# A change to a kernel

A Trainium2 kernel in Tile. Each change is traced through the code before it is run; then its result is given, and at the end why.

## The inputs

From the reference program:

~~~python
D_MODEL = 1024
BATCH = 1
SEQ = 256
DEPTH = 2
D_FF = 2816
FFN_RES = 0.5
EPS = 1e-6
SSM_HEADS = 16
SSM_HEAD_DIM = 64
SSM_D = SSM_HEADS * SSM_HEAD_DIM
SSM_GROUPS = 4
SSM_STATE = 128
SSM_CONV = 4
SSM_CHUNK = 128
SSM_XBC = SSM_D + 2 * SSM_GROUPS * SSM_STATE
MLA_HEADS = 8
MLA_Q_RANK = 384
MLA_KV_RANK = 256
MLA_NOPE = 64
MLA_ROPE = 32
MLA_QK = MLA_NOPE + MLA_ROPE
MLA_V = 64
ROPE_THETA = 10000.0
SWA_Q_HEADS = 8
SWA_KV_HEADS = 2
SWA_HD = 64
SWA_WINDOW = 128
GLA_HEADS = 4
GLA_DK = 64
GLA_DV = 128
GLA_RANK = 16
GLA_TAU = 16.0
GLA_CHUNK = 64
Q_BLOCK = 128
IN_EVEN = SSM_D + SSM_XBC + SSM_HEADS + MLA_Q_RANK + MLA_KV_RANK + MLA_ROPE
OUT_EVEN = SSM_D + MLA_HEADS * MLA_V
IN_ODD = (SWA_Q_HEADS * SWA_HD + 2 * SWA_KV_HEADS * SWA_HD
          + 2 * GLA_HEADS * GLA_DK + GLA_HEADS * GLA_DV + GLA_RANK + GLA_HEADS * GLA_DV)
OUT_ODD = SWA_Q_HEADS * SWA_HD + GLA_HEADS * GLA_DV
N_EVEN = (DEPTH + 1) // 2
N_ODD = DEPTH // 2
_first_inputs = setup_inputs
~~~

The reference program's inputs, by name, type and shape:

~~~text
x: float32 [1, 256, 1024]
positions: int32 [1, 256]
pre_norm: float32 [2, 1024]
pre_w_gate: float32 [2, 1024, 2816]
pre_w_up: float32 [2, 1024, 2816]
pre_w_down: float32 [2, 2816, 1024]
mix_norm: float32 [2, 1024]
post_norm: float32 [2, 1024]
post_w_gate: float32 [2, 1024, 2816]
post_w_up: float32 [2, 1024, 2816]
post_w_down: float32 [2, 2816, 1024]
e_w_in: float32 [1, 1024, 3760]
e_conv_w: float32 [1, 4, 2048]
e_conv_b: float32 [1, 2048]
e_dt_bias: float32 [1, 16]
e_a_log: float32 [1, 16]
e_d_skip: float32 [1, 16]
e_ssm_norm: float32 [1, 1024]
e_q_a_norm: float32 [1, 384]
e_w_q_b: float32 [1, 384, 768]
e_kv_a_norm: float32 [1, 256]
e_w_kv_b: float32 [1, 256, 1024]
e_q_norm: float32 [1, 96]
e_k_norm: float32 [1, 96]
e_w_out: float32 [1, 1536, 1024]
o_w_in: float32 [1, 1024, 2320]
o_q_norm: float32 [1, 64]
o_k_norm: float32 [1, 64]
o_sinks: float32 [1, 8]
o_w_gate_b: float32 [1, 16, 256]
o_gate_bias: float32 [1, 256]
o_gla_norm: float32 [1, 128]
o_w_out: float32 [1, 1024, 1024]
~~~

## The kernel

This version passes the check below. Parts that the changes do not touch are left out, as marked.

~~~python
import numpy as np
import concourse.bass as bass
import concourse.tile as tile
from concourse import mybir
dt = mybir.dt
F32 = dt.float32
F32R = dt.float32r
BF16 = dt.bfloat16
I32 = dt.int32
AF = mybir.ActivationFunctionType
ALU = mybir.AluOpType
X = mybir.AxisListType.X
P = 128
S = 256
D = 1024
KT = D // P
FF = 2816
NF = FF // P
G0 = 4
LAG = 6
TURN = 8
EPS = 1e-6
BIG = 1e30
TWO_PI = 2.0 * np.pi
# ... lines 25 to 30 stand in the diff
               ("k_rope", 32), ("inv", 16), ("swa_q", 64), ("swa_k", 64), ("sinks", 8), ("gla", 128)):
    ROW[_n] = slice(_c, _c + _w)
    _c += _w
ROW_N = _c
SQ = {n: slice(i * P, (i + 1) * P) for i, n in enumerate(("ident", "u", "u64"))}
def two_pi_parts():
    parts, rest = [], TWO_PI
    for _ in range(3):
        m, e = np.frexp(rest)
        p = float(np.ldexp(np.floor(m * 4096), e - 12))
        parts.append(p)
        rest -= p
    return parts + [rest]
class Stream:
    def __init__(self, nc, pool, flat, raw_bufs, bufs):
        self.nc, self.pool, self.flat = nc, pool, flat
        self.raw_bufs, self.bufs = raw_bufs, bufs
        self.off = 0
        self.n = 0
    def load(self, widths):
        nc = self.nc
        res = []
        for i, x in enumerate(widths):
            raw = self.pool.tile([P, x], F32, tag="raw", name=f"raw{self.n}_{i}", bufs=self.raw_bufs)
            nc.sync.dma_start(out=raw, in_=self.flat[self.off:self.off + P * x].rearrange("(p w) -> p w", w=x))
# ... lines 56 to 62 stand in the diff
        return res
class Net:
    def __init__(self, tc, edge, big, sb, wp, ps, args):
        self.tc, self.nc = tc, tc.nc
        self.edge, self.big, self.sb, self.ps, self.args = edge, big, sb, ps, args
        self.st = Stream(self.nc, wp, args["w"], 4, 8)
        self.k = 0
# ... lines 70 to 72 left out
    def blk(self, shape, name, dtype=F32, grp="b"):
        size = int(np.prod(shape[1:])) * 4
        tag, bufs = next((t, n) for t, m, n in self.POOLS[grp] if size <= m)
        return self.big.tile(shape, dtype, tag=tag, name=f"{name}_{self.uid()}", bufs=bufs)
    def small(self, shape, name, dtype=F32, bufs=1):
        return self.sb.tile(shape, dtype, tag="s_" + name, name=f"{name}_{self.uid()}", bufs=bufs)
    def bank(self, shape, name):
        return self.ps.tile(shape, F32, tag="ps", name=f"p_{name}_{self.uid()}", bufs=4)
    def sbank(self, shape, name, grp="b"):
        return self.ps.tile(shape, F32, tag="p" + grp, name=f"m_{name}_{self.uid()}", bufs=2)
    tbank = sbank
    def transpose(self, out, in_):
        k = in_.shape[0]
        return self.nc.tensor.transpose(out, in_, self.ident[:k, :k])
    def order(self, later, earlier):
        self.tc.add_manual_dep(later.ins, earlier.ins.name,
                               mybir.DependencyInfo(mybir.DependencyClass.NoSync, mybir.DependencyReason.DATA), reason="order")
    def in_turn(self, run):
        for a, b in zip(run, run[1:]):
            self.order(b, a)
    POOLS = {"a": (("a4", 4096, 9),), "b": (("b1", 1024, 2), ("b2", 2048, 4), ("b4", 4096, 13))}
    def constants(self):
        nc, a = self.nc, self.args
        self.sq = self.sb.tile([P, 3 * P], F32, tag="sq", name="sq", bufs=1)
        nc.gpsimd.dma_start(out=self.sq, in_=a["sq"])
# ... lines 98 to 103 stand in the diff
        nc.gpsimd.dma_start(out=self.row, in_=a["row"].partition_broadcast(P))
        self.conv = self.small([P, 16, 5], "conv")
        nc.gpsimd.dma_start(out=self.conv, in_=a["conv"])
        kq = self.small([96, 2], "kq")
        nc.gpsimd.dma_start(out=kq, in_=a["kq"])
        self.wg = self.small([17, 256], "wg")
        nc.gpsimd.dma_start(out=self.wg, in_=a["wg"])
# ... lines 111 to 119 left out
        nc.scalar.copy(out=self.identb, in_=self.ident)
# ... lines 121 to 123 left out
        after = out_[:, 0]
# ... lines 125 to 136 left out
    def rope_tables(self):
# ... lines 138 to 149 left out
        for _ in range(2):
# ... lines 151 to 165 left out
        for nm, row in (("q", "q_rope"), ("k", "k_rope")):
            g = self.row[:, ROW[row]]
            cg = self.small([P, 2, 2, 16], "cg" + nm)
            sg = self.small([P, 2, 2, 16], "sg" + nm)
# ... lines 170 to 180 left out
    def split(self, hi, lo, src):
        self.nc.scalar.copy(out=hi, in_=src)
        self.nc.vector.tensor_tensor(out=lo, in0=src, in1=hi.bitcast(F32), op=ALU.subtract)
    def power(self, out, in_):
        self.pow = self.nc.gpsimd.tensor_tensor(out=out, in0=in_, in1=self.mhalf[:, :in_.shape[1]], op=ALU.pow)
# ... lines 186 to 188 left out
    def hk(hT, k):
        return hT[k // 2][:, k % 2, 0, :], hT[k // 2][:, k % 2, 1, :]
    def norm(self, x, t, g, hT):
        nc = self.nc
        ss = self.small([P, 4], "ss", bufs=2)
        junk = self.small([P, 512], "junk")
        for h in range(2):
            nc.scalar.activation(out=junk, in_=x[:, h * 512:(h + 1) * 512], func=AF.Square, scale=1.0 / 32,
                                 accum_out=ss[:, h:h + 1])
# ... lines 198 to 201 left out
        for h in range(2):
# ... lines 203 to 205 left out
            for j in range(4):
                last = self.transpose(tp[:, j, :], h_[:, h * 512 + j * P:h * 512 + (j + 1) * P])
# ... lines 208 to 213 left out
    def mm_tok(self, out, at, ks, t, w, first, last):
        mm = self.nc.tensor.matmul
        c = slice(t * P, (t + 1) * P)
        for i, k in enumerate(ks):
# ... lines 218 to 220 left out
            mm(out, ah, wh, start=first and i == 0, stop=False)
            mm(out, al, wh, start=False, stop=False)
            mm(out, ah, wl, start=False, stop=last and i == len(ks) - 1)
    def in_tok(self, out, hT, t, w, n, per):
        for s, (hi, lo) in enumerate(w):
            ww = [(hi[:, j * n:(j + 1) * n], lo[:, j * n:(j + 1) * n]) for j in range(per)]
            self.mm_tok(out, lambda k: self.hk(hT, k), range(per * s, per * s + per), t, ww, s == 0, s == len(w) - 1)
    def in_ch(self, out, hT, w):
        mm = self.nc.tensor.matmul
        hi, lo = w
        for k in range(KT):
            cs = slice(k * P, (k + 1) * P)
            xh, xl = self.hk(hT, k)
# ... lines 234 to 246 stand in the diff
        acc = [[self.bank([P, 512], "acc") for _ in range(2)] for _ in range(2)]
        def step(k, w, t, halves=(0, 1)):
            ah, al = at(k, t)
            for h in halves:
                s = slice(h * 512, (h + 1) * 512)
                o = acc[t][h]
                first = nc.tensor.matmul(o, ah, w[0][:, s], start=k == 0, stop=False)
                nc.tensor.matmul(o, al, w[0][:, s], start=False, stop=False)
                nc.tensor.matmul(o, ah, w[1][:, s], start=False, stop=k == nk - 1)
                if t and turned and 2 * (k - nk + lag) + h >= turn:
                    self.order(first, turned.pop(0))
        def finish(t, h):
            s = slice(h * 512, (h + 1) * 512)
            nc.vector.scalar_tensor_tensor(out=x[t][:, s], in0=acc[t][h], scalar=scale, in1=x[t][:, s],
                                           op0=ALU.mult, op1=ALU.add)
            return after(t, h) or []
        turned = []
        held, k = [], 0
# ... lines 265 to 279 left out
    def ffn(self, hT, x, after):
        nc, st = self.nc, self.st
        act = [[self.blk([P, 4, S], f"act{s}{i}", F32R, grp="ab"[s == "l" and i > 1]) for i in range(6)] for s in "hl"]
        n0 = G0 * P
        wg = [s for _ in range(2) for s in st.load([2 * n0, 2 * n0])]
        wu = [s for _ in range(2) for s in st.load([2 * n0, 2 * n0])]
        for t in range(2):
            pg, pu = self.bank([P, n0], "g"), self.bank([P, n0], "u")
            self.in_tok(pg, hT, t, wg, n0, 2)
            self.in_tok(pu, hT, t, wu, n0, 2)
# ... lines 290 to 306 stand in the diff
            nc.scalar.activation(out=sg, in_=sg, func=AF.Silu)
            nc.vector.tensor_tensor(out=sg, in0=sg, in1=v[:, 1, :], op=ALU.mult)
            self.split(act[0][f // 4][:, f % 4, :], act[1][f // 4][:, f % 4, :], sg)
        def at(k, t):
# ... lines 311 to 324 stand in the diff
        o = self.sbank([P, 4, P], "att_o", "a")
        for j in range(4):
            for b in range(t + 1):
                for e in range(2):
# ... lines 329 to 346 stand in the diff
                nc.scalar.copy(out=pt[:, 4 * j:4 * j + 4, :], in_=tp)
        return pt
    def conv_silu(self, c, b, out):
        nc = self.nc
        cw = self.conv[:, c, :]
        v = self.small([P, S], "cv", bufs=3)
        nc.scalar.activation(out=v, in_=b, func=AF.Identity, scale=cw[:, 3:4], bias=cw[:, 4:5])
        for s in (1, 2, 3):
            nc.vector.scalar_tensor_tensor(out=v[:, s:], in0=b[:, :S - s], scalar=cw[:, 3 - s:4 - s], in1=v[:, s:],
                                           op0=ALU.mult, op1=ALU.add)
        th = self.small([P, S], "cth", bufs=2)
        self.tanh = nc.scalar.activation(out=th, in_=v, func=AF.Tanh)
        return nc.vector.scalar_tensor_tensor(out=out, in0=th, scalar=1.0, in1=v, op0=ALU.add, op1=ALU.mult)
    def apply_rope(self, out, x, t, which, nh):
        nc = self.nc
        cg, sg = self.rope[which]
        tmp = self.small([P, nh, 2, 16], f"rtmp{nh}")
        for h in range(2):
# ... lines 365 to 371 stand in the diff
        u = self.sq[:, SQ["u"]]
        w1 = [s for _ in range(2) for s in st.load([800, 800])]
        w2 = [s for _ in range(2) for s in st.load([576, 576])]
        dtv = self.small([P, 2, 16], "dtv")
        pe = self.small([P, 2, 32], "pe")
        ssn = self.small([P, 2, 4], "ssn")
# ... lines 378 to 380 left out
        for t in range(2):
            c = slice(t * P, (t + 1) * P)
            pq, pk = self.bank([P, 400], "qa"), self.bank([P, 288], "kva")
            self.in_tok(pq, hT, t, w1, 400, 2)
            self.in_tok(pk, hT, t, w2, 288, 2)
            nc.vector.tensor_tensor(out=dtv[:, t, :], in0=pq[:, :16], in1=row[:, ROW["dt_bias"]], op=ALU.add)
            junk = self.small([P, 512], "junk")
# ... lines 388 to 394 stand in the diff
            nc.vector.scalar_tensor_tensor(out=qn[:, :384], in0=pq[:, 16:], scalar=rsn[:, t, 0:1], in1=row[:, ROW["q_a"]], op0=ALU.mult, op1=ALU.mult)
            nc.vector.scalar_tensor_tensor(out=qn[:, 384:], in0=pk[:, :256], scalar=rsn[:, t, 1:2], in1=row[:, ROW["kv_a"]], op0=ALU.mult, op1=ALU.mult)
            tp = self.tbank([P, 3, P], "qaT", "a")
            for j in range(3):
                self.transpose(tp[:, j, :], qn[:, j * P:(j + 1) * P])
            self.split(qaT[0][:, :, c], qaT[1][:, :, c], tp)
            tp = self.tbank([P, 2, P], "kvT", "a")
            for j in range(2):
                self.transpose(tp[:, j, :], qn[:, (3 + j) * P:(4 + j) * P])
            self.split(kvT[:, 0, :, c], kvT[:, 1, :, c], tp)
        BC = [self.blk([P, 4, S], n) for n in ("BT", "CT")]
        def xbc(c, out):
            w = st.load([D])[0]
            b = self.bank([P, S], "xbc")
            self.in_ch(b, hT, w)
# ... lines 410 to 416 stand in the diff
        sq = self.small([P, 2, 8], "sqs")
        for t in range(2):
            qn = self.blk([P, 8, 96], "qnat", grp="a")
            qr = self.blk([P, 8, 2, 16], "qr")
            for j in range(2):
                b = self.bank([P, 4, 96], "qb")
                bf = b.rearrange("p a b -> p (a b)")
                for k in range(3):
                    self.mm_tok(bf, lambda k: (qaT[0][:, k, :], qaT[1][:, k, :]), [k], t,
                                [(wq[k][0][:, j * 384:(j + 1) * 384], wq[k][1][:, j * 384:(j + 1) * 384])], k == 0, k == 2)
                hs = slice(4 * j, 4 * j + 4)
                junk = self.small([P, 512], "junk")[:, :384].rearrange("p (a b) -> p a b", a=4)
                nc.scalar.activation(out=junk, in_=b, func=AF.Square)
# ... lines 430 to 438 stand in the diff
                    self.transpose(tp[:, i, :], qn[:, 4 * j + i, :])
                nc.scalar.copy(out=qT[t][:, 4 * j:4 * j + 4, :], in_=tp)
        xbc(12, BC[1][:, 0, :])
        wkv = st.load([D, D])
        for t in range(2):
            if t == 1:
                xbc(13, BC[1][:, 1, :])
            kn = self.blk([P, 8, 96], "knat", grp="a")
            pr = self.small([P, 1, 2, 16], "pr")
            self.apply_rope(pr, pe[:, t:t + 1, :].rearrange("p a (s d) -> p a s d", s=2), t, "k", 1)
            rk = self.small([P, 8], "rk", bufs=2)
            for j in range(2):
                b = self.bank([P, 4, P], "kvb")
# ... lines 452 to 455 left out
                hs = slice(4 * j, 4 * j + 4)
                junk = self.small([P, 512], "junk")[:, :256].rearrange("p (a b) -> p a b", a=4)
                nc.scalar.activation(out=junk, in_=b[:, :, :64], func=AF.Square)
                nc.vector.tensor_reduce(out=rk[:, hs], in_=junk, op=ALU.add, axis=X)
                nc.scalar.copy(out=V[:, t, hs, :], in_=b[:, :, 64:])
                nc.scalar.copy(out=kn[:, hs, :64], in_=b[:, :, :64])
            nc.vector.tensor_scalar(out=rk, in0=rk, scalar1=ssn[:, t, 2:3], scalar2=1.0 / 96, op0=ALU.add, op1=ALU.mult)
            nc.vector.tensor_scalar(out=rk, in0=rk, scalar1=EPS, scalar2=None, op0=ALU.add)
            self.power(rk, rk)
            nc.vector.tensor_tensor(out=kn[:, :, :64], in0=kn[:, :, :64], in1=rk.unsqueeze(2).broadcast_to([P, 8, 64]), op=ALU.mult)
            nc.gpsimd.tensor_tensor(out=kn[:, :, 64:], in0=pr.rearrange("p a s d -> p a (s d)").broadcast_to([P, 8, 32]),
                                    in1=rk.unsqueeze(2).broadcast_to([P, 8, 32]), op=ALU.mult)
            for j in range(2):
                tp = self.tbank([96, 4, P], "kT", "a")
                for i in range(4):
# ... lines 471 to 477 stand in the diff
        nc.scalar.activation(out=ea, in_=row[:, ROW["a_log"]], func=AF.Exp)
        a = self.small([P, 32], "a")
        nc.vector.scalar_tensor_tensor(out=a.rearrange("p (t h) -> p t h", t=2), in0=dts, scalar=-1.0,
                                       in1=ea.unsqueeze(1).broadcast_to([P, 2, 16]), op0=ALU.mult, op1=ALU.mult)
        ba = self.sbank([P, 32], "acs")
        mm(ba, u, a, start=True, stop=True)
# ... lines 484 to 488 left out
        nc.scalar.copy(out=at_, in_=bt)
# ... lines 490 to 492 left out
        nc.scalar.activation(out=eacs, in_=acs[:, 16:], func=AF.Exp)
        for i in (2, 3):
            xbc(12 + i, BC[1][:, i, :])
        den = self.small([P, 2, 8], "den")
        mx = self.small([P, 2, 8], "mx")
        PT = {}
        def softmax(t):
            n = 4 >> t
            kw = P * (t + 1)
            pr = [self.blk([P, 8 // (t + 1), kw], f"p{t}", grp="a") for _ in range(t + 1)]
            for j in range(8 // n):
                b = self.sbank([P, n, kw], "sc", "a")
                for i in range(n):
                    h = n * j + i
                    for kb in range(t + 1):
                        mm(b[:, i, kb * P:(kb + 1) * P], qT[t][:, h, :], kT[kb][:, h, :], start=i == 0 and kb == 0, stop=False,
                           skip_group_check=True)
                mm(b, self.identb, self.mask[:, 2 * P - kw:].unsqueeze(1).broadcast_to([P, n, kw]), start=False, stop=True, skip_group_check=True)
                hs = slice(n * j, n * j + n)
                nc.vector.tensor_reduce(out=mx[:, t, hs], in_=b, op=ALU.max, axis=X)
                nc.vector.scalar_tensor_tensor(out=mx[:, t, hs], in0=mx[:, t, hs], scalar=-1.0, in1=sq[:, t, hs], op0=ALU.mult, op1=ALU.mult)
# ... lines 514 to 529 stand in the diff
        def decays(t):
            c = slice(t * P, (t + 1) * P)
            b = self.sbank([P, 4, P], "CB")
            for g in range(4):
                mm(b[:, g, :], BC[0][:, g, c], BC[1][:, g, c], start=True, stop=True)
            cb = self.blk([P, 4, P], "cb")
            nc.vector.tensor_tensor(out=cb, in0=b, in1=u.unsqueeze(1).broadcast_to([P, 4, P]), op=ALU.mult)
            E = [self.blk([P, 8, P], f"E{t}{j}") for j in range(2)]
            for j in range(2):
                h = 16 * t + 8 * j
                nc.gpsimd.dma_start(out=E[j], in_=rows[h:h + 8, :].partition_broadcast(P))
            for g in range(4):
                eb = E[g // 2][:, 4 * (g % 2):4 * (g % 2) + 4, :]
# ... lines 543 to 550 stand in the diff
                nc.vector.tensor_tensor(out=eb, in0=eb, in1=cb[:, g:g + 1, :].broadcast_to([P, 4, P]), op=ALU.mult)
            return E
        E0 = decays(0)
        xs = [self.blk([P, D], f"xs{t}") for t in range(2)]
        xd = [self.blk([P, D], f"xd{t}") for t in range(2)]
        def hv(a):
            return a.rearrange("p (h d) -> p h d", d=64)
        for half in range(2):
            xT = self.blk([P, 4, S], "xT")
            for i in range(4):
                xbc(4 * half + i, xT[:, i, :])
            for t in range(2):
                tp = self.tbank([P, 4, P], "xsT")
                for i in range(4):
                    self.transpose(tp[:, i, :], xT[:, i, t * P:(t + 1) * P])
                cs = slice(512 * half, 512 * half + 512)
                hs = slice(8 * half, 8 * half + 8)
# ... lines 568 to 617 left out
        tp = self.tbank([P, 4, P], "Bn", "b")
        for g in range(4):
            self.transpose(tp[:, g, :], BC[0][:, g, :P])
        nc.scalar.copy(out=Bn, in_=tp)
# ... lines 622 to 643 left out
        self.proj(12, at, x, 1.0, after, lag=8, turn=9)
    def mixer1(self, hT, x, after):
        nc, st, row = self.nc, self.st, self.row
        mm = nc.tensor.matmul
# ... lines 648 to 658 left out
        qT = [qT_[:, t] for t in range(2)]
        sq = self.small([P, 2, 8], "ssq")
        rk = self.small([P, 2, 2], "srk")
        ga = self.small([P, 2, 16], "ga")
        for t in range(2):
            c = slice(t * P, (t + 1) * P)
            pk, pq = self.bank([P, 272], "kvg"), self.bank([P, 512], "q")
# ... lines 666 to 670 left out
            junk = self.small([P, 512], "junk")
# ... lines 672 to 677 left out
            for g in range(2):
                nc.vector.scalar_tensor_tensor(out=kn[:, g, :, :], in0=pk[:, 64 * g:64 * g + 64].unsqueeze(1).broadcast_to([P, 2, 64]),
                                               scalar=rk[:, t, g:g + 1], in1=gg.unsqueeze(1).broadcast_to([P, 2, 64]), op0=ALU.mult, op1=ALU.mult)
            tp = self.tbank([P, 2, P], "kT", "a")
            for g in range(2):
                self.transpose(tp[:, g, :], kn[:, g].rearrange("p a b -> p (a b)"))
            nc.scalar.copy(out=kT[:, :, c], in_=tp)
            self.in_tok(pq, hT, t, w2, 512, 2)
            qn = self.blk([P, 8, 64], "sqn", grp="a")
            junk = self.small([P, 512], "junk")
            nc.scalar.activation(out=junk, in_=pq, func=AF.Square)
            nc.vector.tensor_reduce(out=sq[:, t, :], in_=junk.rearrange("p (a b) -> p a b", a=8), op=ALU.add, axis=X)
            nc.vector.tensor_scalar(out=sq[:, t, :], in0=sq[:, t, :], scalar1=64 * EPS, scalar2=None, op0=ALU.add)
            self.power(sq[:, t, :], sq[:, t, :])
            nc.vector.tensor_tensor(out=qn, in0=pq.rearrange("p (a b) -> p a b", a=8), in1=sq[:, t, :].unsqueeze(2).broadcast_to([P, 8, 64]), op=ALU.mult)
# ... lines 693 to 699 stand in the diff
        PT = {}
        oT = [self.blk([P, 2, 4, P], f"oT{t}", F32R, grp="a") for t in range(2)]
        def scores(t):
            n = 4 >> t
            kw = P * (t + 1)
            m = 8 // (t + 1)
            pr = [self.blk([P, m, kw], f"p{t}", grp="a") for _ in range(t + 1)]
            dist = self.dist[:, 0, :] if t == 0 else self.dist[:, 1:, :].rearrange("p a b -> p (a b)")
            for jj in range(0, 8 // n, 2):
                bs = [self.sbank([P, n, kw], "sc", "a") for _ in range(2)]
                hs = lambda par, i: jj * n + 2 * i + par
                run = []
                for i in range(n):
                    for par, q in ((1, 0), (1, 1), (0, 0), (0, 1)):
                        p, c = slice(64 * par, 64 * par + 64), slice(64 * q, 64 * q + 64)
                        h = hs(par, i)
                        run.append(mm(bs[par][c, i, :], qT[t][p, h // 2, c], kT[p, h // 4, :kw], start=True, stop=True, skip_group_check=True))
                self.in_turn(run)
                for par in range(2):
                    for i in range(n):
                        h = hs(par, i)
                        o = pr[h // m][:, h % m, :]
                        nc.vector.scalar_tensor_tensor(out=o, in0=dist, scalar=-(2.0 ** -(h + 1)), in1=bs[par][:, i, :], op0=ALU.mult, op1=ALU.add)
            return pr
        def window(t, pr):
            m = 8 // (t + 1)
            for i in range(t + 1):
                nc.vector.tensor_reduce(out=mx[:, t, m * i:m * i + m], in_=pr[i], op=ALU.max, axis=X)
            nc.vector.tensor_tensor(out=mx[:, t, :], in0=mx[:, t, :], in1=row[:, ROW["sinks"]], op=ALU.max)
            nc.vector.tensor_tensor(out=es[:, t, :], in0=row[:, ROW["sinks"]], in1=mx[:, t, :], op=ALU.subtract)
            nc.scalar.activation(out=es[:, t, :], in_=es[:, t, :], func=AF.Exp)
            nc.vector.tensor_scalar(out=mx[:, t, :], in0=mx[:, t, :], scalar1=-1.0, scalar2=None, op0=ALU.mult)
            for h in range(8):
                o = pr[h // m][:, h % m, :]
                nc.scalar.activation(out=o, in_=o, func=AF.Exp, bias=mx[:, t, h:h + 1], accum_out=den[:, t, h:h + 1])
# ... lines 735 to 756 stand in the diff
            for c in range(2):
                self.in_ch(b[:, c, :], hT, w[c])
            return b
        def by_tok(put):
            w = [s for _ in range(2) for s in st.load([D, D])]
            for t in range(2):
                b = self.bank([P, 512], "tok")
                self.in_tok(b, hT, t, w, 512, 2)
                put(t, b)
        bk, bq = by_ch("gk"), by_ch("gq")
        gv_ = self.blk([P, 2, 512], "gv")
        gv = [gv_[:, t] for t in range(2)]
        by_tok(lambda t, b: nc.scalar.copy(out=gv[t], in_=b))
        n = [P, 2, 4, 64]
        b = self.sbank(n, "cum")
        for c in range(2):
# ... lines 773 to 787 stand in the diff
        qdec, ken = qk[:, :2], [qk[:, 2 + t] for t in range(2)]
        nc.vector.tensor_tensor(out=kend, in0=bk, in1=flat(left), op=ALU.mult)
        nc.vector.tensor_tensor(out=kinv, in0=bk, in1=ex[:, 1], op=ALU.mult)
        nc.vector.scalar_tensor_tensor(out=qdec, in0=bq, scalar=0.125, in1=ex[:, 0], op0=ALU.mult, op1=ALU.mult)
        tp = self.tbank([P, 2, 2, P], "ken")
        for t in range(2):
            for c in range(2):
                self.transpose(tp[:, t, c, :], kend[:, c, t * P:(t + 1) * P])
        nc.scalar.copy(out=qk[:, 2:].rearrange("p t (c k) -> p t c k", c=2), in_=tp)
        att = self.blk([P, 2, 4, P], "att")
        nc.gpsimd.memset(att, 0.0)
        bs = [self.sbank([P, 4, P], "att") for _ in range(2)]
        run = []
        for t in range(2):
            for i in range(2):
                for par, q in ((1, 0), (1, 1), (0, 0), (0, 1)):
                    p, o = slice(64 * par, 64 * par + 64), slice(64 * q, 64 * q + 64)
                    c = slice(t * P + 64 * q, t * P + 64 * q + 64)
                    run.append(mm(bs[par][o, 2 * t + i, o], kinv[p, i, c], qdec[p, i, c], start=True, stop=True, skip_group_check=True))
        self.in_turn(run)
        for par in range(2):
            for q in range(2):
                o = slice(64 * q, 64 * q + 64)
                nc.vector.copy_predicated(att.rearrange("p t (a b) l -> p (t a) b l", b=2)[o, :, par, o],
                                          u64[o, o].bitcast(I32).unsqueeze(1).broadcast_to([64, 4, 64]), bs[par][o, :, o])
        St_ = self.blk([P, 3, 2, P], "St")
        St = {ch + 1: St_[:, ch] for ch in range(3)}
        kvb = {}
        for chs in ((0, 2), (1,)):
            b = self.sbank([P, len(chs), 2, P], "kv")
            for i, ch in enumerate(chs):
                kvb[ch] = b[:, i]
# ... lines 820 to 826 stand in the diff
            else:
# ... lines 828 to 833 stand in the diff
            g = gate[t]
            nc.scalar.activation(out=g, in_=b, func=AF.Tanh, scale=0.5)
            nc.vector.scalar_tensor_tensor(out=g, in0=g, scalar=1.0, in1=b, op0=ALU.add, op1=ALU.mult)
            nc.vector.scalar_tensor_tensor(out=g.rearrange("p (h d) -> p h d", h=4), in0=g.rearrange("p (h d) -> p h d", h=4), scalar=0.5,
                                           in1=row[:, ROW["gla"]].unsqueeze(1).broadcast_to([P, 4, P]), op0=ALU.mult, op1=ALU.mult)
# ... lines 839 to 854 stand in the diff
                nc.scalar.activation(out=junk[:, :P], in_=b2[h % 2][:, h // 2, :], func=AF.Square, scale=P ** -0.5, accum_out=ss[:, h:h + 1])
            nc.vector.tensor_scalar(out=ss, in0=ss, scalar1=EPS, scalar2=None, op0=ALU.add)
            self.power(ss, ss)
            on = self.blk([P, 512], "gon")
            for h in range(4):
                s = slice(P * h, P * h + P)
                nc.vector.scalar_tensor_tensor(out=on[:, s], in0=b2[h % 2][:, h // 2, :], scalar=ss[:, h:h + 1], in1=gate[t][:, s], op0=ALU.mult, op1=ALU.mult)
            tp = self.tbank([P, 4, P], "gT", "a")
            for j in range(4):
                self.transpose(tp[:, j, :], on[:, j * P:(j + 1) * P])
            self.split(yT[t][:, 0], yT[t][:, 1], tp)
# ... lines 866 to 868 left out
        self.proj(8, at, x, 1.0, after, turn=8, lag=6)
    def run(self, out, steps):
# ... lines 871 to 873 left out
        g, hT = self.gain(steps[0][1], nc.scalar), self.new_hT()
# ... lines 875 to 881 left out
        for i, (what, _) in enumerate(steps):
            hT = self.step(what, hT, x, steps[i + 1][1] if i + 1 < len(steps) else None, out)
# ... lines 884 to 900 left out
def program(tc, args, out, steps=STEPS):
    with tc.tile_pool(name="edge", bufs=1) as edge, tc.tile_pool(name="big", bufs=1) as big, \
            tc.tile_pool(name="w", bufs=1) as wp, tc.tile_pool(name="sb", bufs=1) as sb, \
            tc.tile_pool(name="ps", bufs=1, space=bass.MemoryType.PSUM) as ps:
# ... lines 905 to 934 left out
def pack_mixer1(w_in, w_out):
    q, k, v, gq, gk, gv, ga, gr = np.split(w_in, np.cumsum([512, 128, 128, 256, 256, 512, 16]), axis=1)
# ... lines 937 to 946 left out
def layout(i, steps=STEPS):
# ... lines 948 to 965 left out
    before = (a[:, None] <= a[None, :]).astype(np.float32)
    same = (a[:, None] // 64 == a[None, :] // 64).astype(np.float32)
    sq = {"ident": np.eye(P, dtype=np.float32), "u": before, "u64": before * same}
    after = (a[None, :] > a[:, None]) * np.float32(BIG)
# ... lines 970 to 983 left out
~~~

## The check

Each version is built for the chip and then run in the instruction-level simulator with its race detector on. The run must end, and the outputs must be finite and agree with the reference within bounds. A version can fail by a data race, a semaphore race, a deadlock, NaN or inf, wrong values, a read of memory that it has not written, or a refusal by the build. The simulator fills memory that was never written with NaN and refuses most reads of bytes that still belong to an earlier tile. Tile gives a tile its slot at its first write; tiles of one tag take their slots in the order in which the code first writes them, while other ready work may be reordered; a deadlock over slots is found when the kernel is built. The race detector takes semaphore waits and drains, with what follows from them, as order. Queue order serves between TensorE's matmuls and transposes, except in the row-tile case below; on another engine it does not order a compute instruction's write after an earlier compute instruction's read, whatever the distance. It also counts as data races, when nothing orders them, two engines on one PSUM bank and 32-partition quadrant, reads included; two matmuls from different row tiles of one tiling mode into one bank and quadrant; and two Pool instructions in which different Q7 cores both read or both write the same 16 partitions, the cores being counted from each operand's start partition. A wait on an engine's compute instruction covers its earlier compute instructions. Most reads of SBUF or PSUM bytes last written under another tensor's name are refused, padding included.

## Change 1, to the kernel above

~~~diff
--- before.py
+++ after.py
@@ -25,6 +25,15 @@
 LOG1P = [1.0, -0.4999990165233612, 0.3332996368408203, -0.24954134225845337, 0.1967593878507614,
          -0.15305590629577637, 0.10603651404380798, -0.056959498673677444, 0.01985144428908825,
          -0.0032440212089568377]
+def by_roots(c):
+    r = np.roots(c[::-1])
+    root, = (float(x.real) for x in r if x.imag == 0)
+    pairs = [(1.0, -float(x.real), float(x.imag) ** 2) for x in r if x.imag > 0]
+    m = np.sqrt(abs(c[-1]))
+    pairs[0] = tuple(float(f * y) for f, y in zip((m, m, m * m), pairs[0]))
+    assert c[-1] < 0 and len(pairs) == 4
+    return root, pairs
+ROOT, PAIRS = by_roots(LOG1P)
 ROW = {}
 _c = 0
 for _n, _w in (("dt_bias", 16), ("a_log", 16), ("d_skip", 16), ("q_a", 384), ("kv_a", 256), ("q_rope", 32),
@@ -56,7 +65,9 @@
             self.off += P * x
             hi = self.pool.tile([P, x], F32R, tag="wh", name=f"wh{self.n}_{i}", bufs=self.bufs)
             lo = self.pool.tile([P, x], F32R, tag="wl", name=f"wl{self.n}_{i}", bufs=self.bufs)
-            nc.scalar.copy(out=hi, in_=raw)
+            self.cast = nc.scalar.copy(out=hi, in_=raw)
+            if i == 0:
+                self.first = self.cast
             nc.vector.tensor_tensor(out=lo, in0=raw, in1=hi.bitcast(F32), op=ALU.subtract)
             res.append((hi, lo))
         self.n += 1
@@ -98,6 +109,9 @@
         self.ident = self.sq[:, SQ["ident"]]
         self.mhalf = self.small([P, 8], "mhalf")
         nc.gpsimd.memset(self.mhalf, -0.5)
+        self.roots = self.small([P, 4], "roots")
+        for i, (_, shift, _) in enumerate(PAIRS):
+            nc.gpsimd.memset(self.roots[:, i:i + 1], shift)
     def constants_more(self):
         nc, a = self.nc, self.args
         self.row = self.sb.tile([P, ROW_N], F32, tag="row", name="row", bufs=1)
@@ -234,13 +248,16 @@
             mm(out, hi[:, cs], xh, start=k == 0, stop=False)
             mm(out, hi[:, cs], xl, start=False, stop=False)
             mm(out, lo[:, cs], xh, start=False, stop=k == KT - 1)
-    def in_ch2(self, out, hT, w):
+    def in_ch2(self, out, hT, w, within=None):
         mm = self.nc.tensor.matmul
         hi, lo = w
         for k in range(KT):
             cs = slice(k * P, (k + 1) * P)
-            mm(out, hi[:, cs], hT[k // 2][:, k % 2], start=k == 0, stop=k == KT - 1, skip_group_check=True)
-            mm(out[:, 0, :], lo[:, cs], self.hk(hT, k)[0], start=False, stop=k == KT - 1, skip_group_check=True)
+            first = mm(out, hi[:, cs], hT[k // 2][:, k % 2], start=k == 0, stop=k == KT - 1, skip_group_check=True)
+            run = [first] + within() if k == 0 and within else []
+            second = mm(out[:, 0, :], lo[:, cs], self.hk(hT, k)[0], start=False, stop=k == KT - 1, skip_group_check=True)
+            if run:
+                self.in_turn(run + [second])
     def proj(self, nk, at, x, scale, after, turn=TURN, lag=LAG):
         nc, st = self.nc, self.st
         after(None, 0)
@@ -290,17 +307,20 @@
             sg = self.blk([P, n0], "sg")
             nc.scalar.activation(out=sg, in_=pg, func=AF.Silu)
             nc.vector.tensor_tensor(out=sg, in0=sg, in1=pu, op=ALU.mult)
-            tp = self.tbank([P, G0, P], "ffT", "a")
-            for j in range(G0):
-                self.transpose(tp[:, j, :], sg[:, j * P:(j + 1) * P])
-            c = (slice(None), slice(0, G0), slice(t * P, (t + 1) * P))
-            self.split(act[0][0][c], act[1][0][c], tp)
+            def turn(t=t, sg=sg):
+                tp = self.tbank([P, G0, P], "ffT", "a")
+                run = [self.transpose(tp[:, j, :], sg[:, j * P:(j + 1) * P]) for j in range(G0)]
+                c = (slice(None), slice(0, G0), slice(t * P, (t + 1) * P))
+                self.split(act[0][0][c], act[1][0][c], tp)
+                return run
+            if t == 0:
+                turn()
         for f in range(G0, NF):
             w = st.load([D, D])
             v = self.blk([P, 2, S], "sg")
             for j in range(2):
                 b = self.bank([P, 2, S], "gu"[j])
-                self.in_ch2(b, hT, w[j])
+                self.in_ch2(b, hT, w[j], turn if (f, j) == (G0 + 1, 0) else None)
                 nc.scalar.copy(out=v[:, j, :], in_=b[:, 1, :])
                 nc.vector.tensor_tensor(out=v[:, j, :], in0=v[:, j, :], in1=b[:, 0, :], op=ALU.add)
             sg = v[:, 0, :]
@@ -311,14 +331,28 @@
             c = slice(t * P, (t + 1) * P)
             return act[0][k // 4][:, k % 4, c], act[1][k // 4][:, k % 4, c]
         self.proj(NF, at, x, 0.5, after)
-    def log1p_exp(self, v, e, name):
+    def log1p_exp(self, v, e, name, behind=None):
         nc = self.nc
-        nc.scalar.activation(out=e, in_=v, func=AF.Abs)
+        first = nc.scalar.activation(out=e, in_=v, func=AF.Abs)
+        if behind is not None:
+            self.order(first, behind)
         nc.scalar.activation(out=e, in_=e, func=AF.Exp, scale=-1.0)
         acc = self.blk(list(v.shape), name)
         nc.vector.tensor_scalar(out=acc, in0=e, scalar1=LOG1P[-1], scalar2=None, op0=ALU.mult)
         for c in LOG1P[-2::-1]:
             nc.vector.scalar_tensor_tensor(out=acc, in0=acc, scalar=c, in1=e, op0=ALU.add, op1=ALU.mult)
+        return acc
+    def neg_log1p_exp(self, v, e, name):
+        nc = self.nc
+        nc.scalar.activation(out=e, in_=v, func=AF.Abs)
+        nc.scalar.activation(out=e, in_=e, func=AF.Exp, scale=-1.0)
+        acc, sq_ = self.blk(list(v.shape), name), self.blk([P, 2] + list(v.shape[1:]), name + "q")
+        sq = [sq_[:, i] for i in range(2)]
+        nc.vector.scalar_tensor_tensor(out=acc, in0=e, scalar=-ROOT, in1=e, op0=ALU.add, op1=ALU.mult)
+        for i, (scale, _, add) in enumerate(PAIRS):
+            q = sq[i % 2]
+            nc.scalar.activation(out=q, in_=e, func=AF.Square, scale=scale, bias=self.roots[:, i:i + 1])
+            nc.vector.scalar_tensor_tensor(out=acc, in0=q, scalar=add, in1=acc, op0=ALU.add, op1=ALU.mult)
         return acc
     def attend(self, t, pt, v, out):
         nc = self.nc
@@ -329,18 +363,20 @@
                     h = 2 * j + e
                     nc.tensor.matmul(o[64 * e:64 * e + 64, j, :], v(b, h), pt(b, h), start=b == 0, stop=b == t, skip_group_check=True)
         self.split(out[0], out[1], o)
-    def normalize(self, p, den):
+    def normalize(self, p, den, eng=None):
         n, k = p.shape[1:]
         rden = self.small([P, n], f"rden{n}", bufs=2)
         self.nc.vector.reciprocal(out=rden, in_=den)
-        self.nc.gpsimd.tensor_tensor(out=p, in0=p, in1=rden.unsqueeze(2).broadcast_to([P, n, k]), op=ALU.mult)
-    def turn_probs(self, p, n, name):
+        (eng or self.nc.gpsimd).tensor_tensor(out=p, in0=p, in1=rden.unsqueeze(2).broadcast_to([P, n, k]), op=ALU.mult)
+    def turn_probs(self, p, n, name, behind=None):
         nc = self.nc
         pt = self.blk([P, 8, P], name, grp="a")
         for j in range(2):
             tp = self.tbank([P, 4, P], "pT", "a")
             for i in range(4):
-                self.transpose(tp[:, i, :], p(4 * j + i))
+                first = self.transpose(tp[:, i, :], p(4 * j + i))
+                if i == 0 and behind is not None:
+                    self.order(first, behind)
             if (n + j) % 2:
                 nc.vector.tensor_copy(out=pt[:, 4 * j:4 * j + 4, :], in_=tp)
             else:
@@ -365,7 +401,7 @@
             shape = [P, nh, 16]
             nc.gpsimd.tensor_tensor(out=out[:, :, h, :], in0=x[:, :, h, :], in1=cg[:, t, h:h + 1, :].broadcast_to(shape), op=ALU.mult)
             nc.gpsimd.tensor_tensor(out=tmp[:, :, h, :], in0=x[:, :, 1 - h, :], in1=sg[:, t, h:h + 1, :].broadcast_to(shape), op=ALU.mult)
-        nc.gpsimd.tensor_tensor(out=out, in0=out, in1=tmp, op=ALU.add)
+        return nc.gpsimd.tensor_tensor(out=out, in0=out, in1=tmp, op=ALU.add)
     def mixer0(self, hT, x, after):
         nc, st, row = self.nc, self.st, self.row
         mm = nc.tensor.matmul
@@ -388,7 +424,7 @@
             nc.scalar.activation(out=junk[:, :384], in_=pq[:, 16:], func=AF.Square, scale=384.0 ** -0.5, accum_out=ssn[:, t, 0:1])
             nc.scalar.activation(out=junk[:, :256], in_=pk[:, :256], func=AF.Square, scale=1.0 / 16, accum_out=ssn[:, t, 1:2])
             nc.scalar.copy(out=pe[:, t, :], in_=pk[:, 256:])
-            nc.scalar.activation(out=junk[:, :32], in_=pk[:, 256:], func=AF.Square, accum_out=ssn[:, t, 2:3])
+            squares = nc.scalar.activation(out=junk[:, :32], in_=pk[:, 256:], func=AF.Square, accum_out=ssn[:, t, 2:3])
             nc.vector.tensor_scalar(out=ssn[:, t, 0:2], in0=ssn[:, t, 0:2], scalar1=EPS, scalar2=None, op0=ALU.add)
             self.power(rsn[:, t, :], ssn[:, t, 0:2])
             qn = self.blk([P, 640], "qn", grp="a")
@@ -410,7 +446,9 @@
             return self.conv_silu(c, b, out)
         for i in range(4):
             xbc(8 + i, BC[0][:, i, :])
-        wq = st.load([768, 768]) + st.load([768])
+        wq = st.load([768, 768])
+        self.order(st.first, squares)
+        wq += st.load([768])
         V = self.blk([P, 2, 8, 64], "V", grp="a")
         qT = [self.blk([96, 8, P], f"qT{t}", grp="a") for t in range(2)]
         kT = [self.blk([96, 8, P], f"kT{t}", grp="a") for t in range(2)]
@@ -430,9 +468,10 @@
                 nc.vector.tensor_reduce(out=sq[:, t, hs], in_=junk, op=ALU.add, axis=X)
                 nc.scalar.copy(out=qn[:, hs, :64], in_=b[:, :, :64])
                 nc.scalar.copy(out=qr[:, hs, :, :], in_=b[:, :, 64:].rearrange("p a (s d) -> p a s d", s=2))
-            self.apply_rope(qn[:, :, 64:].rearrange("p a (s d) -> p a s d", s=2), qr, t, "q", 8)
+            roped = self.apply_rope(qn[:, :, 64:].rearrange("p a (s d) -> p a s d", s=2), qr, t, "q", 8)
             nc.vector.tensor_scalar(out=sq[:, t, :], in0=sq[:, t, :], scalar1=96 * EPS, scalar2=None, op0=ALU.add)
             self.power(sq[:, t, :], sq[:, t, :])
+            self.order(self.pow, roped)
             for j in range(2):
                 tp = self.tbank([96, 4, P], "qT", "a")
                 for i in range(4):
@@ -471,7 +510,7 @@
                     self.transpose(tp[:, i, :], kn[:, 4 * j + i, :])
                 nc.scalar.activation(out=kT[t][:, 4 * j:4 * j + 4, :], in_=tp, func=AF.Copy, scale=self.kgain)
         e = self.small([P, 2, 16], "dte")
-        l1 = self.log1p_exp(dtv, e, "dtl")
+        l1 = self.log1p_exp(dtv, e, "dtl", squares)
         dts = self.edge.tile([P, 2, 16], F32, tag="dts", name="dts", bufs=1)
         nc.vector.scalar_tensor_tensor(out=dts, in0=dtv, scalar=0.0, in1=l1, op0=ALU.max, op1=ALU.add)
         ea = self.small([P, 16], "ea")
@@ -514,16 +553,18 @@
                 for i in range(n):
                     h = n * j + i
                     m = 8 // (t + 1)
-                    nc.scalar.activation(out=pr[h // m][:, h % m, :], in_=b[:, i, :], func=AF.Exp, scale=sq[:, t, h:h + 1],
-                                         bias=mx[:, t, h:h + 1], accum_out=den[:, t, h:h + 1])
+                    self.exp = nc.scalar.activation(out=pr[h // m][:, h % m, :], in_=b[:, i, :], func=AF.Exp, scale=sq[:, t, h:h + 1],
+                                                    bias=mx[:, t, h:h + 1], accum_out=den[:, t, h:h + 1])
                 m = 8 // (t + 1)
                 h = n * j
                 self.normalize(pr[h // m][:, h % m:h % m + n, :], den[:, t, hs])
             for kb in range(t + 1):
                 PT[t, kb] = self.turn_probs(lambda h: pr[h // m][:, h % m, kb * P:(kb + 1) * P], kb, f"pT{t}{kb}")
         oT = [self.blk([P, 2, 4, P], f"oT{t}", F32R, grp="a") for t in range(2)]
+        exps = []
         for t in range(2):
             softmax(t)
+            exps.append(self.exp)
             self.attend(t, lambda b, h: PT[t, b][:, h, :], lambda b, h: V[:, b, h, :],
                         (oT[t][:, 0], oT[t][:, 1]))
         dec = self.small([P, 16], "dec")
@@ -543,8 +584,8 @@
                 for i in range(4):
                     h = t * 16 + 4 * g + i
                     first = nc.scalar.activation(out=eb[:, i, :], in_=eb[:, i, :], func=AF.Relu, scale=-1.0, bias=acs[:, h:h + 1])
-                    if t == g == i == 0:
-                        self.order(first, self.tanh)
+                    if g == i == 0:
+                        self.order(first, exps[t])
                 nc.scalar.activation(out=eb, in_=eb, func=AF.Exp, scale=-1.0)
                 if t == 0:
                     nc.gpsimd.tensor_copy(out=dec[:, 4 * g:4 * g + 4].unsqueeze(2), in_=eb[:, :, P - 1:P])
@@ -693,7 +734,7 @@
             tp = self.tbank([P, 4, P], "qT", "a")
             for j in range(4):
                 self.transpose(tp[:, j, :], qn[:, 2 * j:2 * j + 2, :].rearrange("p a b -> p (a b)"))
-            nc.vector.tensor_copy(out=qT[t], in_=tp)
+            nc.scalar.copy(out=qT[t], in_=tp)
         den = self.small([P, 2, 8], "den")
         mx = self.small([P, 2, 8], "mx")
         es = self.small([P, 2, 8], "es")
@@ -735,22 +776,24 @@
             nc.vector.tensor_tensor(out=den[:, t, :], in0=den[:, t, :], in1=es[:, t, :], op=ALU.add)
             for j in range(2 * t + 2):
                 h, n = 4 * j // (t + 1), 4 // (t + 1)
-                self.normalize(pr[h // m][:, h % m:h % m + n, :], den[:, t, h:h + n])
+                self.normalize(pr[h // m][:, h % m:h % m + n, :], den[:, t, h:h + n], nc.vector)
+        def attention(t, pr, behind=None):
+            m = 8 // (t + 1)
             for kb in range(t + 1):
-                PT[t, kb] = self.turn_probs(lambda h: pr[h // m][:, h % m, kb * P:(kb + 1) * P], kb, f"pT{t}{kb}")
-        pr = [scores(t) for t in range(2)]
-        for t in range(2):
-            window(t, pr[t])
+                PT[t, kb] = self.turn_probs(lambda h: pr[h // m][:, h % m, kb * P:(kb + 1) * P], kb, f"pT{t}{kb}", behind)
             self.attend(t, lambda b, h: PT[t, b][:, h, :], lambda b, h: V[:, b, h // 4, :],
                         (oT[t][:, 0], oT[t][:, 1]))
+        pr = [scores(t) for t in range(2)]
+        for t in range(2):
+            window(t, pr[t])
+        attention(0, pr[0])
         b = self.sbank([P, 2, 256], "g")
         for t in range(2):
             mm(b[:, t, :], gaT[:, t * P:(t + 1) * P], self.wg, start=True, stop=True)
         v, e, g_ = [self.blk([P, 2, 256], n) for n in ("gv", "ge", "gg")]
         nc.scalar.copy(out=v, in_=b)
-        l1 = self.log1p_exp(v, e, "gl")
-        nc.vector.scalar_tensor_tensor(out=g_, in0=v, scalar=0.0, in1=l1, op0=ALU.min, op1=ALU.subtract)
-        nc.vector.tensor_scalar(out=g_, in0=g_, scalar1=1.0 / 16, scalar2=None, op0=ALU.mult)
+        l1 = self.neg_log1p_exp(v, e, "gl")
+        nc.vector.scalar_tensor_tensor(out=g_, in0=v, scalar=0.0, in1=l1, op0=ALU.min, op1=ALU.add)
         def by_ch(name):
             w = st.load([D, D])
             b = self.bank([P, 2, S], name)
@@ -773,15 +816,15 @@
             for t in range(2):
                 mm(b[:, c, 2 * t:2 * t + 2, :].rearrange("p a b -> p (a b)"), g_[:, t, c * P:(c + 1) * P], u64, start=True, stop=True)
         cum, left = self.blk(n, "cum"), self.blk(n, "left")
-        nc.vector.tensor_copy(out=cum, in_=b)
+        nc.scalar.copy(out=cum, in_=b)
         nc.vector.tensor_tensor(out=left, in0=cum[:, :, :, 63:64].broadcast_to(n), in1=cum, op=ALU.subtract)
         ex = self.blk([P, 2, 2, S], "gex")
         bl = self.small([P, 2, 4], "bl")
         flat = lambda v: v.rearrange("p c a b -> p c (a b)")
-        nc.scalar.activation(out=left, in_=left, func=AF.Exp)
-        nc.scalar.activation(out=ex[:, 1], in_=flat(cum), func=AF.Exp, scale=-1.0)
-        nc.scalar.activation(out=ex[:, 0], in_=flat(cum), func=AF.Exp)
-        nc.scalar.activation(out=bl, in_=cum[:, :, :, 63], func=AF.Exp)
+        nc.scalar.activation(out=left, in_=left, func=AF.Exp, scale=1.0 / 16)
+        nc.scalar.activation(out=ex[:, 1], in_=flat(cum), func=AF.Exp, scale=-1.0 / 16)
+        nc.scalar.activation(out=ex[:, 0], in_=flat(cum), func=AF.Exp, scale=1.0 / 16)
+        nc.scalar.activation(out=bl, in_=cum[:, :, :, 63], func=AF.Exp, scale=1.0 / 16)
         kk = self.blk([P, 4, S], "gkk")
         kend, kinv = kk[:, :2], kk[:, 2:]
         qk = self.blk([P, 4, S], "gqk")
@@ -820,7 +863,7 @@
                 t, r = ch // 2, slice(64 * (ch % 2), 64 * (ch % 2) + 64)
                 for h in range(4):
                     p = slice(64 * (h % 2), 64 * (h % 2) + 64)
-                    mm(kvb[ch][p, h // 2, :], ken[t][r, 64 * h:64 * h + 64], gv[t][r, P * h:P * h + P], start=True, stop=True)
+                    last = mm(kvb[ch][p, h // 2, :], ken[t][r, 64 * h:64 * h + 64], gv[t][r, P * h:P * h + P], start=True, stop=True)
         for ch in range(3):
             if ch == 0:
                 nc.scalar.copy(out=St[1], in_=kvb[0])
@@ -828,6 +871,7 @@
                 for c in range(2):
                     nc.vector.scalar_tensor_tensor(out=St[ch + 1][:, c, :], in0=St[ch][:, c, :], scalar=bl[:, c, ch:ch + 1],
                                                    in1=kvb[ch][:, c, :], op0=ALU.mult, op1=ALU.add)
+        attention(1, pr[1], last)
         gate_ = self.blk([P, 2, 512], "ggate")
         gate = [gate_[:, t] for t in range(2)]
         def put_gate(t, b):
@@ -839,16 +883,23 @@
         by_tok(put_gate)
         yT = [self.blk([P, 2, 4, P], f"gT{t}", F32R, grp="a") for t in range(2)]
         bo = [self.sbank([P, 2, 2, P], "o") for _ in range(2)]
+        half = [slice(0, 64), slice(64, 128)]
+        run = []
+        for t in range(2):
+            for h in range(4):
+                run.append(mm(bo[h % 2][:, t, h // 2, :], att[:, t, h, :], gv[t][:, P * h:P * h + P],
+                              start=t == 0 and h < 2, stop=False, skip_group_check=True))
+        for t in range(2):
+            for i in range(2):
+                for par, q in ((1, 0), (1, 1), (0, 0), (0, 1)):
+                    ch = 2 * t + q
+                    if ch:
+                        p = half[par]
+                        run.append(mm(bo[par][half[q], t, i, :], qdec[p, i, 64 * ch:64 * ch + 64], St[ch][p, i, :], start=False,
+                                      stop=True, skip_group_check=True))
+        self.in_turn(run)
         for t in range(2):
             b2 = [b[:, t] for b in bo]
-            for h in range(4):
-                b = b2[h % 2]
-                p = slice(64 * (h % 2), 64 * (h % 2) + 64)
-                chs = [ch for ch in (2 * t, 2 * t + 1) if ch]
-                mm(b[:, h // 2, :], att[:, t, h, :], gv[t][:, P * h:P * h + P], start=True, stop=False, skip_group_check=True)
-                for ch in chs:
-                    o = slice(64 * (ch % 2), 64 * (ch % 2) + 64)
-                    mm(b[o, h // 2, :], qdec[p, h // 2, 64 * ch:64 * ch + 64], St[ch][p, h // 2, :], start=False, stop=ch == chs[-1], skip_group_check=True)
             ss = self.small([P, 4], "ssg", bufs=2)
             junk = self.small([P, 512], "junk")
             for h in range(4):
~~~

### Trace

Step 1. The hunks, in order.
- by_roots: host factoring of LOG1P into ROOT and four PAIRS.
- Stream.load: keeps handles of the ScalarE casts.
- constants: a [P, 4] tile `roots` (tag s_roots), four Pool memsets.
- in_ch2: optional `within` instructions between the first two k=0 matmuls.
- ffn: the t=1 "ffT" transposes (tag pa) move into f=5, j=0.
- log1p_exp gains `behind`; neg_log1p_exp is new, with a "glq" tile in b4.
- normalize may run on VectorE; turn_probs gains `behind`; apply_rope returns its add.
- mixer0: order edges from `squares`, `roped` and `exps`.
- mixer1: two PSUM evacuations move to ScalarE; attention(1) moves after the kv states; the 1/16 moves into the exponents; the matmuls on `bo` use one start per bank and a fixed order.

Step 2. Is the factoring right? LOG1P has ten entries, and the old Horner loop gives e·(c0 + … + c9·e^9). `np.roots(c[::-1])` receives c9 first, as it must. Nine roots make one real root and four pairs if the unpack and the assert hold; real input gives exact zero imaginary parts for real roots. With c9 < 0 and a positive value on [0, 1], a real root lies above 1. Then -p = |c9|·(e - root)·prod((e - re)² + im²). The first pair is scaled by (m, m, m²) with m² = |c9|, so Square(m·e - m·re) + m²·im² supplies |c9|. The root count itself is not computed by hand; a second real root would stop the import.

Step 3. neg_log1p_exp: `acc = (e - ROOT)*e`, then four times `(q + add)*acc`. The sign is negative, and `op0=ALU.min, op1=ALU.add` gives min(v,0) - log1p, as before. Every factor is of one sign on [0, 1], so no cancellation arises there. q alternates between two halves of "glq": trip 0 writes half 0, trip 2 rewrites it after VectorE read it in trip 0. Both accesses are to one Tile tile, so its dependency tracking waits. The shape is [P, 2] + [2, 256], 4096 bytes, tag b4. The bias `self.roots[:, i:i+1]` is [P, 1] fp32 in SBUF, all four columns written by memset in constants, under that name. The ScalarE page allows a per-partition pointer bias.

Step 4. The slots of b2 (four): v, e and gl are first written, then gg, each 2048 bytes. Four tiles fit; cum then takes a slot after v, e or gl is done with. No cycle: gg depends only on v and gl.

Step 5. The 1/16: g_ is unscaled, cum is its sum, left is a difference of cum. All four Exp lines carry 1/16 (or -1/16), `bl` included. Is there another reader of cum or g_? The printed lines between show only the matmul that sums g_. The values agree.

Step 6. ffn: `turn(t=t, sg=sg)` binds defaults, so after the loop `turn` is the t=1 one, and only t=0 is called directly. b2 slots: sg0, sg1, v4, v5. v6 can take the slot of sg0, freed by the t=0 turn; v7 can take that of sg1, freed at f=5. At f=5 the PE order is first, four transposes, second. The transposes need sg1, which depends on the earlier pg and pu only. The accumulator is one ps bank, while tp lies in a pa bank, so the start bits of the open group stay intact. act[0][0][:, :, 128:256] is written before proj reads it. `run` is `[first] + []` in no case: for other k the conditional covers the whole sum and gives [].

Step 7. Order edges in mixer0. `st.first` is the first cast of load([768, 768]), later in the code than `squares`, and both are on ScalarE. `squares` needs pk, whose weights were cast earlier. Can the delay hold raw or wh slots that squares needs? The w1 and w2 tiles and those of the four xbc calls come before wq in tag order, so no. `self.pow` after `roped`: both on Pool, in code order. decays(t) behind exps[t]: decays(0) is called after both softmax calls, so the list holds two entries. All edges point backwards in the code.

Step 8. attention(1). pr[1] (two a4 tiles) now lives until after the kv matmuls. a4 has nine slots. In code order there follow pT00, oT0, then pT10, pT11, oT1, yT0, yT1. Live at the peak of attention(1): two pr, two pT, two oT, plus whatever V and the others in left-out lines hold. Between attention(0) and attention(1) no printed line first-writes an a4 tile, and none uses a pa bank: "g", "cum", "ken", "att" and "kv" default to pb. So nothing that `last` needs waits for pr[1]. `last` is bound at ch=1, h=3. yT needs slots that pr and pT give back before. The grp of V and qT_ is in left-out lines.

Step 9. The `bo` matmuls. Each bo is [P, 2, 2, P] = 512 fp32, one bank. `start=t == 0 and h < 2` fires for h=0 on bo[0] and h=1 on bo[1]. The PSUM page says that the start flag clears the bits of the whole bank over the written quadrants, and later groups without it overwrite where bits are clear. h=2, h=3 and every t=1 att matmul hit clear columns: overwrite. Could an accumulating qdec matmul come before its att matmul? `self.in_turn(run)` puts the eight att matmuls first. The qdec ones then add: t=0 has four (ch=1 only), t=1 has eight.

Step 10. Row tiles: par=1 reads rows 64-127 and writes only bo[1]; par=0 reads rows 0-63 and writes only bo[0]. Two row tiles of the 64-row mode never meet in one bank. The att matmuls use all 128 rows, another mode, so queue order serves. The readers at the end wait for the tile's writers through Tile. Chunk 0's half never sees stop, but the PSUM page gives the last flag no effect and skip_group_check is set.

Step 11. kv states: ch 0 and 2 share a bank with rows 0-63 both; ch 1 has its own bank. The added handle alters nothing there.

Step 12. Engine moves. `nc.scalar.copy(out=cum, in_=b)` and the copy to qT read PSUM, write fp32 SBUF: legal for ScalarE. normalize on `nc.vector` takes two SBUF inputs, both from partition 0, so no quadrant hazard. rden has two slots and is read right after it is written. The column memsets of roots run on Pool from partition 0, so each core keeps its own partitions.

Step 13. Weighing. No fault was followed to a failure. The riskiest new access is the accumulation on `bo` with a single start per bank; `start=t == 0 and h < 2` together with `self.in_turn(run)` closes it. Left open are the root count in by_roots and the a4 total with left-out tiles. The forecast is that the version passes.

Verdict before the run: it passes the check (chance of passing: 87 in 100).

### Result

The version passed the check.

## Why change 1 passed

A near version deadlocked:

~~~text
DeadlockException: Deadlock detected!
Tile gl_605_7446 (needed by I-7450, InstActivation from kernel.py::353) is waiting for a slot of tag 'b2' of pool 'big' (bufs=4); all of that tag's slots are held by ge_601_7439, gl_603_7444, gl_604_7445, gv_600_7438.
Tile p_acc_648_7918 (needed by I-7934, InstMatmult from kernel.py::270) is waiting for a slot of tag 'ps' of pool 'ps' (bufs=4); all of that tag's slots are held by p_gk_606_7469, p_gq_607_7530, p_tok_633_7796, p_tok_634_7824.
[cut]
~~~

From that version to this one:

~~~diff
--- before.py
+++ after.py
@@ -347,5 +347,6 @@
         nc.scalar.activation(out=e, in_=v, func=AF.Abs)
         nc.scalar.activation(out=e, in_=e, func=AF.Exp, scale=-1.0)
-        acc, *sq = [self.blk(list(v.shape), name) for _ in range(3)]
+        acc, sq_ = self.blk(list(v.shape), name), self.blk([P, 2] + list(v.shape[1:]), name + "q")
+        sq = [sq_[:, i] for i in range(2)]
         nc.vector.scalar_tensor_tensor(out=acc, in0=e, scalar=-ROOT, in1=e, op0=ALU.add, op1=ALU.mult)
         for i, (scale, _, add) in enumerate(PAIRS):
~~~

The tightest place is slot tag `b2`, which has four slots: `POOLS` gives `("b2", 2048, 4)`. In `neg_log1p_exp`, `v`, `e` and `acc` are [P, 2, 256], 2048 bytes per partition each, and the squares need room beside them.

Here `sq_` is [P, 2, 2, 256], which is 4096 bytes, so `blk` puts it in `b4`. Then `gv`, `ge`, `gl` and `gg` fill `b2` exactly.

The near version took `acc, *sq` as three 2048-byte tiles. Its message shows `gv_600`, `ge_601`, `gl_603` and `gl_604` holding all four slots while `gl_605` waits. By the order of the comprehension, these three are `acc` and the two squares.

None can give way. `q = sq[i % 2]` uses the first square again at `i` = 2, and VectorE's read of it there needs `acc` from trip 1, which needs the waiting second square. `e` feeds every trip, and `v` is read after the function returns. The blocked `p_acc` is likely a consequence: no gate values, so `p_gk` and `p_gq` stay held.

The rule comes from the code (`POOLS`, `size <= m`) and the message. The near version yields no program, so nothing reaches a chip. Agreement on hardware is not run.

The trace in hindsight. The forecast was right. Steps 3 and 4 decided it: "4096 bytes, tag b4" recounts as 2·2·256·4, and "Four tiles fit" matches four 2048-byte tiles in `b2`. Step 4 did not say that a separate second square would be a fifth.

Step 9's eight `att` and four plus eight `qdec` matmuls recount correctly. 

The result settles the doubts left open: the root count in step 2, since the unpack and `assert` let the module import, and the `a4` total in step 8, which rested on left-out lines for `V` and `qT_`. It does not show what the bank-wide start on `bo` does on a chip; that rests on the PSUM page.

To carry over. When a rewrite adds scratch tiles that are reused across loop trips, compute each one's bytes and tag and count the tiles live together against that tag's slots. A tile used again on a later trip holds its slot until that trip.
